# A change to a kernel

A Trainium2 kernel in Tile for eight cores. Each change is traced through the code before it is run; then its result is given, and at the end why.

## The inputs

From the reference program:

~~~python
D_MODEL = 1024
BATCH = 1
SEQ = 2048
DEPTH = 1
CHUNK = 64
EPS = 1e-6
HEAD_DV = 64
MIX_W = D_MODEL
RET_W = MIX_W // 4
GLA_W = MIX_W // 4
HG_W = MIX_W - RET_W - GLA_W
RET_HEADS = RET_W // HEAD_DV
HG_HEADS = HG_W // HEAD_DV
GLA_HEADS = GLA_W // HEAD_DV
RET_DK = 64
HG_DK = 64
GLA_DK = HEAD_DV // 2
RET_KW = RET_HEADS * RET_DK
HG_FD = HG_HEADS * HG_DK
GLA_KW = GLA_HEADS * GLA_DK
GLA_RANK = 16
GLA_GATE_NORM = 16.0
ROPE_BASE = 10000.0
D_FF = 256 * ((8 * D_MODEL // 3 + 255) // 256)
CONV_W = 3
IN_SIZES = (RET_KW, RET_KW, RET_W, RET_W,
            HG_FD, HG_FD, HG_W, HG_W,
            GLA_KW, GLA_KW, GLA_W, GLA_W, GLA_RANK)
N_IN = sum(IN_SIZES)
kernel_name = "hybrid_ret_hgrn2_gla_convffn_adaln"
_drawn_inputs = setup_float32
def setup_float32(seed: int = 0) -> dict:
    key = jax.random.key(0)
    ks = jax.random.split(key, 15)
    f32 = jnp.float32
    def nrm(k, shape, s):
        return jax.random.normal(k, shape, f32) * s
    return {
        "x": nrm(ks[0], (BATCH, SEQ, D_MODEL), 1.0),
        "c": nrm(ks[1], (BATCH, D_MODEL), 1.0),
        "w_in": nrm(ks[2], (DEPTH, D_MODEL, N_IN), D_MODEL ** -0.5),
        "w_gla_up": nrm(ks[3], (DEPTH, GLA_RANK, GLA_KW), GLA_RANK ** -0.5),
        "b_gla": nrm(ks[4], (DEPTH, GLA_KW), 0.01),
        "lb_logits": nrm(ks[5], (DEPTH, HG_FD), 0.5),
        "head_gain": 1.0 + nrm(ks[6], (DEPTH, MIX_W), 0.02),
        "w_out": nrm(ks[7], (DEPTH, MIX_W, D_MODEL), MIX_W ** -0.5),
        "w_ada": nrm(ks[8], (DEPTH, D_MODEL, 6 * D_MODEL), 0.5 * D_MODEL ** -0.5),
        "b_ada": nrm(ks[9], (DEPTH, 6 * D_MODEL), 0.01),
        "w_up": nrm(ks[10], (DEPTH, D_MODEL, 2 * D_FF), D_MODEL ** -0.5),
        "conv_w": nrm(ks[11], (DEPTH, CONV_W, 2 * D_FF), CONV_W ** -0.5),
        "conv_b": nrm(ks[12], (DEPTH, 2 * D_FF), 0.01),
        "w_down": nrm(ks[13], (DEPTH, D_FF, D_MODEL), D_FF ** -0.5),
        "final_gain": 1.0 + nrm(ks[14], (D_MODEL,), 0.02),
    }
def setup_float32(seed=0):
    import zlib
    import numpy as np
    out = dict(_drawn_inputs(seed))
    spreads = {}
    factors = {'b_gla': 25.135,
     'head_gain': 71.122,
     'b_ada': 4.607,
     'conv_b': 106.994,
     'final_gain': 22.307}
    for name, (base, spread) in spreads.items():
        noise = np.random.default_rng([zlib.crc32(name.encode()), seed]).standard_normal(out[name].shape)
        drawn = base * np.exp(spread * noise) if base else spread * noise
        out[name] = __import__('jax').numpy.asarray(drawn.astype(out[name].dtype))
    for name, factor in factors.items():
        out[name] = (out[name] * factor).astype(out[name].dtype)
    return out
def setup_inputs():
    return {k: jnp.asarray(v).astype(jnp.bfloat16) for k, v in setup_float32(0).items()}
~~~

## The kernel

This version passes the check below. Parts that the changes do not touch are left out, as marked.

~~~python
import numpy as np
import ml_dtypes
import concourse.bass as bass
import concourse.tile as tile
from contextlib import ExitStack
from concourse import mybir
from concourse.libnrt import PhysicalAddress, logical_to_physical_core_id
from concourse.kernels.custom_comms.operand import get_peer_info
BF = mybir.dt.bfloat16
F32 = mybir.dt.float32
U16 = mybir.dt.uint16
ACT = mybir.ActivationFunctionType
ALU = mybir.AluOpType
GROUPS = [list(range(8))]
P = 128
T = 256
KT = 8
DFF = 2816
EPS = 1e-6
# ... lines 20 to 25 left out
def _tables():
    i = np.arange(P)
    ident = np.eye(P)
# ... lines 29 to 34 left out
    cbf = np.concatenate([ident, blk, ones, causal, perm], axis=1)
    base = (i[:, None] // 8 == i[None, :] // 8) & (i[None, :] >= i[:, None])
    parts = [base]
    for h in (8, 16, 32):
        odd = i[(i // h) % 2 == 1]
        parts.append((i[:, None] // (2 * h) == odd[None, :] // (2 * h)) & ((i[:, None] // h) % 2 == 0))
    masks = np.concatenate(parts, axis=1).astype(np.uint16)
# ... lines 42 to 70 left out
def kernel(tc, ins, outs):
    ET = mybir.EngineType
    with tc.manual_schedule(engines={ET.PE, ET.Activation, ET.DVE, ET.Pool, ET.SP}):
        _kernel(tc, ins, outs)
def _kernel(tc, ins, outs):
# ... lines 76 to 82 left out
    w_in = ins["w_in"]
    w_up = ins["w_up"]
    w_down = ins["w_down"]
    w_out = ins["w_out"]
    w_ada = ins["w_ada"]
    SYNC = mybir.DependencyInfo(mybir.DependencyClass.Sync, mybir.DependencyReason.DATA)
    with ExitStack() as es:
        cp = es.enter_context(tc.sbuf_pool(name="cp", bufs=1))
        wp = es.enter_context(tc.sbuf_pool(name="wp", bufs=8))
        pes = ExitStack()
        ps = [pes.enter_context(tc.psum_pool(name="ps", bufs=4))]
        mes = ExitStack()
        mp = mes.enter_context(tc.sbuf_pool(name="mp", bufs=1))
        dp = mes.enter_context(tc.sbuf_pool(name="dp", bufs=2))
        cur = [mp]
        def st(shape, dt, name, tag=None):
            return cur[0].tile(shape, dt, name=name, tag=tag or name)
        def ct(shape, dt, name):
            return cp.tile(shape, dt, name=name)
        def mm(name="mmb"):
            return ps[0].tile([P, 512], F32, name=name, tag="mm")
        def acc(name="accb"):
            return ps[0].tile([P, 512], F32, name=name, tag="acc")
        def pair(name="pair"):
            return ps[0].tile([P, 2, 512], F32, name=name, tag="pair", bufs=2)
        V = nc.vector
        A = nc.scalar
        G = nc.gpsimd
        PE = nc.tensor
        S = nc.sync
        def matmul(o, l, r, start=True, stop=True, **kw):
            return PE.matmul(o, lhsT=l, rhs=r, start=start, stop=stop, **kw)
        def wchunk(name):
            return wp.tile([P, KT, 512], BF, name=name, tag="w")
        def flat(ap):
            return ap.rearrange("p a t -> p (a t)")
        def open_collective(dst):
            ces = ExitStack()
            cc = ces.enter_context(tc.collective(replica_groups=GROUPS, shared_outs=[dst], sems=1))
            return ces, cc
        def send_all(ces, cc, dst, src, pat="R p f -> S p R f"):
            (recv,) = cc.sems
            inc = cc.remote_dma_broadcast_einops(dst, src, remote_sem=recv, repeat=pat)
            cc.wait_inc(recv, inc, acquire=[dst])
            ces.close()
            return cc.last_trigger
        xt = ct([P, 2, 1024], BF, "xt")
        cb = ct([P, 640], BF, "cb")
        sm = st([80, P], BF, "sm")
        wadA = st([P, KT, 256], BF, "wadA", "wadA")
        xsrc = ins["x"][0, :, :].rearrange("(t p) d -> t p d", p=P)
        S.dma_start(out=xt[:, 0, :], in_=xsrc[0])
        pid = S.partition_id()
# ... lines 136 to 141 stand in the diff
        G.dma_start(out=sm[8:56, :], in_=ins["b_ada"][0, :].rearrange("(r p) -> r p", p=P))
        G.dma_start(out=sm[56:64, :], in_=ins["head_gain"][0, :].rearrange("(r p) -> r p", p=P))
        G.dma_start(out=sm[64:65, :], in_=ins["b_gla"][0:1, :])
        gup = st([16, P], BF, "gup")
        G.dma_start(out=gup[:], in_=ins["w_gla_up"][0, :, :])
        def load_cols(dst, src, c0, n, eng=S):
            return eng.dma_start(out=dst, in_=src[0, :, c0:c0 + n].rearrange("(k p) c -> p k c", p=P))
        walow = st([P, KT, 16], BF, "walow")
        wc = []
        def load_chunk(parts):
            w = wchunk(f"wc{len(wc)}")
            ds = [load_cols(w[:, :, d0:d0 + n], w_in, c0, n) for (d0, c0, n) in parts]
            wc.append(w)
            return ds[0]
        ident = cb[:, 0:128]
        blk64 = cb[:, 128:256]
        onesm = cb[:, 256:384]
        causal = cb[:, 384:512]
        perm = cb[:, 512:640]
        load_chunk([(0, 1536, 256)])
        eps = ct([P, 1], F32, "eps")
        V.memset(eps[:], EPS)
        onec = st([P, T], BF, "onec")
        V.memset(onec[:], 1.0)
        onef = ct([P, 1], F32, "onef")
        V.memset(onef[:], 1.0)
        A.preload_act_table_set("natural_log_exp_and_others")
        cps = pair("cps")
        cpsb = cps[:, 0, :].bitcast(BF)
        PE.transpose(cpsb[:, 0:8], sm[0:8, :], ident[0:8, 0:8])
        ctx_ = st([P, 8], F32, "ct")
        cex = st([P, 8], F32, "cex")
        cact = st([P, 8], BF, "cact")
        V.tensor_copy(out=ctx_[:], in_=cpsb[:, 0:8])
        A.activation(out=cex[:], in_=cpsb[:, 0:8], func=ACT.Exp, scale=-1.0)
        V.tensor_scalar(out=cex[:], in0=cex[:], scalar1=1.0, scalar2=None, op0=ALU.add)
        V.reciprocal(out=cex[:], in_=cex[:])
        V.tensor_tensor(out=cact[:], in0=ctx_[:], in1=cex[:], op=ALU.mult)
        def mod_slice(wad, n, name):
            pt = mm()
            for c in range(n):
                for k in range(KT):
                    matmul(pt[:, c:c + 1], wad[:, k, c * P:(c + 1) * P], cact[:, k:k + 1], k == 0, k == KT - 1)
            sl = st([P, n], F32, name)
            V.tensor_copy(out=sl[:], in_=pt[:, 0:n])
            return sl
        def warm(n):
            b = mm("warm")
            for _ in range(n):
                matmul(b[:, 0:P], ident, ident)
        sq_j = st([P, 1024], BF, "sq_j", "sj")
        ssx = st([P, 4], F32, "ssx")
        rsx = st([P, 2], F32, "rsx")
        xn = st([P, 2, 1024], BF, "xn", "td")
        def rstd(dst, a, b):
            V.tensor_scalar(out=dst, in0=b, scalar1=1.0 / 1024, scalar2=EPS, op0=ALU.mult, op1=ALU.add)
            A.activation(out=dst, in_=a, func=ACT.Ln, scale=1.0 / 1024, bias=dst)
            A.activation(out=dst, in_=dst, func=ACT.Exp, scale=-0.5)
        def rms_sq(t):
            A.activation(out=sq_j[:, 0:512], in_=xt[:, t, 0:512], func=ACT.Square, accum_out=ssx[:, 2 * t:2 * t + 1])
            V.scalar_tensor_tensor(out=sq_j[:, 512:1024], in0=xt[:, t, 512:1024], scalar=1.0, in1=xt[:, t, 512:1024], op0=ALU.mult, op1=ALU.mult, accum_out=ssx[:, 2 * t + 1:2 * t + 2])
        rms_sq(0)
        rstd(rsx[:, 0:1], ssx[:, 0:1], ssx[:, 1:2])
        rms_sq(1)
        V.tensor_scalar(out=xn[:, 0, :], in0=xt[:, 0, :], scalar1=rsx[:, 0:1], scalar2=None, op0=ALU.mult)
        rstd(rsx[:, 1:2], ssx[:, 2:3], ssx[:, 3:4])
        warm(20)
        mslA = mod_slice(wadA, 2, "mslA")
        warm(8)
        trigA = send_all(*ccA, mallA[:], mslA[:])
        V.tensor_scalar(out=xn[:, 1, :], in0=xt[:, 1, :], scalar1=rsx[:, 1:2], scalar2=None, op0=ALU.mult)
        rot = st([P, 4, 2, T], BF, "rot", "tc")
        wt = ct([P, 40], F32, "wt")
        masks = st([P, 320], U16, "masks")
        first = load_cols(wc[0][:, :, 256:512], w_in, 1792, 256)
        tc.add_manual_dep(first.ins, trigA.ins.name, SYNC, reason="the exchange goes first")
        load_chunk([(0, 3072, 256)])
        load_cols(walow[:], w_in, 3840, 16)
        load_chunk([(0, 1024, 512)])
        S.dma_start(out=cb[:, 128:640], in_=cbf_d[:, 128:640])
        load_chunk([(0, 2048, 512)])
        S.dma_start(out=rot[:].rearrange("p a t c -> p (a t c)"), in_=rot_d[bass.ds(pid, 1), :, :].rearrange("a p c -> p (a c)"))
        load_chunk([(0, 0, 512)])
        load_chunk([(0, 512, 256), (256, 3328, 256)])
        S.dma_start(out=masks[:], in_=masks_d[:, :])
        S.dma_start(out=wt[:], in_=wt_d[bass.ds(pid, 1), :, :].rearrange("a p c -> p (a c)"))
        wadB = wchunk("wadB")
        S.dma_start(out=wadB[:], in_=w_ada[0, :, bass.ds(pid * 512 + 2048, 512)].rearrange("(k p) c -> p k c", p=P))
        load_chunk([(0, 768, 256), (256, 3584, 256)])
        load_chunk([(0, 2560, 512)])
        A.preload_act_table_set("softplus")
        def warm_q(n):
            b = pair("warmq")
            for _ in range(n):
                matmul(b[:, 0, 0:P], ident, ident)
        smp = pair("smp")
        smpb = smp[:, 0, :].bitcast(BF)
        PE.transpose(smpb[:, 0:65], sm[0:65, :], ident[0:65, 0:65])
        par = ct([P, 65], F32, "par")
        V.tensor_copy(out=par[:], in_=smpb[:, 0:65])
        bada = ct([P, 48], F32, "bada")
        V.tensor_copy(out=bada[:], in_=par[:, 8:56])
        V.tensor_scalar(out=bada[:, 8:16], in0=par[:, 16:24], scalar1=1.0, scalar2=None, op0=ALU.add)
        V.tensor_scalar(out=bada[:, 32:40], in0=par[:, 40:48], scalar1=1.0, scalar2=None, op0=ALU.add)
        hgain = par[:, 56:64]
        nbg = st([P, 1], F32, "nbg")
        V.tensor_scalar(out=nbg[:], in0=par[:, 64:65], scalar1=-1.0, scalar2=None, op0=ALU.mult)
        xpb = [mm()[:].bitcast(BF).rearrange("p (k t) -> p k t", k=2 * 2, t=T) for _ in range(4)]
        for t in range(2):
            for k in range(KT):
                PE.transpose(xpb[k // 2][:, k % 2, t * P:(t + 1) * P], xn[:, t, k * P:(k + 1) * P], ident)
        warm_q(8)
        modA = st([P, 16], F32, "modA")
        V.tensor_tensor(out=modA[:], in0=mallA[:].rearrange("p r c -> p (r c)"), in1=bada[:, 0:16], op=ALU.add)
        hT = st([P, KT, T], BF, "hT", "hT")
        for k in (0, 2, 1, 3, 4, 6, 5, 7):
            if k % 4 < 2:
                V.tensor_scalar(out=hT[:, k, :], in0=xpb[k // 2][:, k % 2, :], scalar1=modA[:, 8 + k:9 + k], scalar2=modA[:, k:k + 1], op0=ALU.mult, op1=ALU.add)
            else:
                A.activation(out=hT[:, k, :], in_=xpb[k // 2][:, k % 2, :], func=ACT.Identity, scale=modA[:, 8 + k:9 + k], bias=modA[:, k:k + 1])
        def projT(bank, half, w, c0, m=P):
            for k in range(KT):
                matmul(bank[0:m, half * T:half * T + T], w[:, k, c0:c0 + m], hT[:, k, :], k == 0, k == KT - 1)
        def proj2(w, c0):
            b = mm()
            projT(b, 0, w, c0)
            projT(b, 1, w, c0 + P)
# ... lines 269 to 283 left out
        for g in range(1, 4):
            G.memset(sd[g][:], 0.0)
        uall = st([P, 8, 468], BF, "uall")
        for i in range(2):
            b = mm()
            for k in range(KT):
                for half in range(2):
                    c0 = i * 256 + half * P
                    matmul(b[:, half * T:half * T + T], WHF[:, k, c0:c0 + P], hT[:, k, :], k == 0 and half == 0, k == KT - 1, skip_group_check=True)
            cs = slice(2 * i, 2 * i + 2)
            A.activation(out=flat(sp[:, cs, :]), in_=b[:], func=ACT.Softplus, scale=-1.0)
            A.activation(out=flat(sz[:, cs, :]), in_=b[:], func=ACT.Softplus)
            V.tensor_scalar(out=lf[:, cs, :], in0=sp[:, cs, :], scalar1=-1.0, scalar2=LOGF_FLOOR, op0=ALU.mult, op1=ALU.max)
            for t in range(2 * i, 2 * i + 2):
                V.tensor_tensor_scan(out=cum[:, t, :], data0=onec[:], data1=lf[:, t, :], initial=0.0, op0=ALU.mult, op1=ALU.add)
        b_al = mm()
        projT(b_al, 0, walow, 0, 16)
        al = st([16, T], BF, "al")
        V.tensor_copy(out=al[:], in_=b_al[0:16, 0:T])
        b = proj2(WA, 0)
        V.tensor_copy(out=qt[:, 4, :], in_=b[:, 0:T])
        V.tensor_scalar(out=kt[:, 4, :], in0=b[:, T:2 * T], scalar1=float(32.0 ** -0.5), scalar2=None, op0=ALU.mult)
        b = mm()
        matmul(b[:, 0:T], gup[:], al[:])
        A.activation(out=sp[:, 4, :], in_=b[:, 0:T], func=ACT.Softplus, scale=-1.0, bias=nbg[:])
        A.preload_act_table_set("natural_log_exp_and_others")
        V.tensor_scalar(out=lf[:, 4, :], in0=sp[:, 4, :], scalar1=-1.0 / 16, scalar2=LOGF_FLOOR, op0=ALU.mult, op1=ALU.max)
        V.tensor_tensor_scan(out=cum[:, 4, :], data0=onec[:], data1=lf[:, 4, :], initial=0.0, op0=ALU.mult, op1=ALU.add)
        x2s = cp.tile([P, 5 * T], F32, name="dbase", tag="x2")
        def diff(w, ref, eng, nm, d=None):
            d = dp.tile([P, 5 * T], F32, name="dd" + nm, tag="dd", bufs=3) if d is None else d
            cv = cum[:].rearrange("p a (b w) -> p (a b) w", w=w)
            eng.tensor_tensor(out=d[:].rearrange("p (b w) -> p b w", w=w), in0=cv, in1=cv[:, :, ref:ref + 1].to_broadcast([P, 5 * T // w, w]), op=ALU.subtract)
            return d
        def etile():
            return dp.tile([P, 5 * T], BF, name="ee", tag="ee", bufs=2)
        A.activation(out=flat(kt[:, 0:4, :]), in_=flat(sz[:]), func=ACT.Exp, scale=-1.0)
        d_lv = {}
        d_end = diff(T, T - 1, G, "e")
        d_base = diff(8, 3, V, "b", x2s)
        d_lv[8] = diff(16, 7, V, "8")
        d_lv[64] = diff(128, 63, G, "64")
        ub = st([P, 468], BF, "ub")
        V.tensor_copy(out=ub[:, 448:453], in_=cum[:, :, T - 1])
        V.tensor_tensor(out=ub[:, 453:458], in0=cum[:, :, T - 1], in1=ub[:, 448:453], op=ALU.subtract)
        V.memset(ub[:, 466:468], 0.0)
        def gated_q(i):
            b = proj2(WHQ, i * 256)
            sg = dp.tile([P, 512], F32, name="qsg", tag=f"t{i + 1}", bufs=1)
            A.activation(out=sg[:], in_=b[:], func=ACT.Exp, scale=-1.0)
            A.activation(out=sg[:], in_=sg[:], func=ACT.Ln, bias=onef[:])
            A.activation(out=sg[:], in_=sg[:], func=ACT.Exp, scale=-1.0)
            return b, sg
# ... lines 337 to 339 left out
        def level(h, eng=V):
# ... lines 341 to 355 left out
        def merge_level(dst, src, h, nh):
# ... lines 357 to 361 left out
            else:
                for b in range(64 // h):
                    pp = slice(2 * h * b, 2 * h * b + h)
# ... lines 365 to 367 left out
        def ret_scores(hd):
            pp = halves(hd)
# ... lines 370 to 380 left out
        def hg_base(hd):
            q = pair("hgb")
            pp = halves(hd)
# ... lines 384 to 389 left out
        def hg_level(h):
            for hd in range(2):
                pp = halves(hd)
# ... lines 393 to 397 left out
        def hg_x():
            for hd in range(2):
                pp = halves(hd)
# ... lines 401 to 404 left out
        def gla_base(j):
            q = pair("glb")
            for i in range(2):
                hd = 2 * j + i
                pp = slice(32 * hd, 32 * hd + 32)
# ... lines 410 to 415 left out
        def gla_levels(j):
            q = pair("gll")
            for i in range(2):
                hd = 2 * j + i
                pp = slice(32 * hd, 32 * hd + 32)
# ... lines 421 to 427 left out
        def gate(w, c0, o):
# ... lines 429 to 445 left out
        def rot_sum(r, dst):
            b = mm()
            matmul(b[:], ident, flat(r[:, 0, :, :]), True, False)
# ... lines 449 to 453 left out
        A.activation(out=e[:], in_=d_end[:], func=ACT.Exp, scale=-1.0)
        V.tensor_tensor(out=flat(kd[:, 2:7, :]), in0=kflat, in1=e[:], op=ALU.mult)
        d_lv[128] = diff(256, 127, G, "128")
        gq1 = gated_q(1)
        b0 = values(0, WHI)
        V.tensor_copy(out=vt[:, 0, 256:768], in_=b0[:])
        e = etile()
        A.activation(out=e[:], in_=d_base[:], func=ACT.Exp, scale=-1.0)
        gated_q2(1, *gq1)
        kb = st([P, 5, T], BF, "kb")
        V.tensor_tensor(out=flat(kb[:]), in0=kflat, in1=e[:], op=ALU.mult)
        b1 = values(1, WHI)
        e = etile()
        A.activation(out=e[:], in_=d_base[:], func=ACT.Exp)
        V.tensor_copy(out=vt[:, 1, 256:768], in_=b1[:])
        qb = st([P, 5, T], BF, "qb", "te")
        V.tensor_tensor(out=flat(qb[:]), in0=qflat, in1=e[:], op=ALU.mult)
# ... lines 471 to 476 left out
        for t in range(2):
            for a in range(5):
                PE.transpose(btv[t][:, a, :], kd[:, a + 2, t * P:(t + 1) * P], ident)
# ... lines 480 to 484 left out
        d_lv[16] = diff(32, 15, G, "16")
        A.copy(out=vt[:, 0, 0:256], in_=v0[:, 0:256])
        A.copy(out=vt[:, 0, 768:1024], in_=v0[:, 256:512])
# ... lines 488 to 490 left out
        A.activation(out=e[:], in_=flat(cum[:]), func=ACT.Exp)
        G.tensor_tensor(out=flat(qi[:, 2:7, :]), in0=qflat, in1=e[:], op=ALU.mult)
        v1 = values(1, WV)
        bt2 = mm()
        bt2v = bt2[:].rearrange("p (t a c) -> p t a c", t=2, a=2)
        for t in range(2):
            for a in range(2):
                matmul(bt2v[:, t, a, :], rk[:, 0, a, t * P:(t + 1) * P], ident, True, False)
                matmul(bt2v[:, t, a, :], rk[:, 1, a, t * P:(t + 1) * P], perm, False, True)
        V.tensor_copy(out=kdt[:, :, 0:2, :], in_=bt2v)
        V.tensor_copy(out=vt[:, 1, 0:256], in_=v1[:, 0:256])
        V.tensor_copy(out=vt[:, 1, 768:1024], in_=v1[:, 256:512])
        ubv = ub[:, 0:448].rearrange("p (a c) -> p a c", c=64)
        uh = mm()
# ... lines 505 to 508 left out
        for hd in range(2):
            pp = halves(hd)
            A.copy(out=ubv[pp, 2:6, :], in_=uhv[pp, :, 64 * hd:64 * hd + 64])
        mslB = mod_slice(wadB, 4, "mslB")
        V.tensor_copy(out=ub[:, 458:462], in_=mslB[:])
        V.tensor_tensor(out=ub[:, 462:466], in0=mslB[:], in1=ub[:, 458:462], op=ALU.subtract)
        ur = mm()
# ... lines 516 to 519 left out
        for hd in range(4):
            pp = slice(32 * hd, 32 * hd + 32)
            A.copy(out=ubv[pp, 6, :], in_=ur[pp, 256 + 64 * hd:256 + 64 * hd + 64])
        urv = ur[:, 0:256].rearrange("p (a c) -> p a c", c=P)
        for hd in range(2):
            pp = halves(hd)
            V.tensor_copy(out=ubv[pp, 0:2, :], in_=urv[pp, :, 64 * hd:64 * hd + 64])
        trigU = send_all(*ccU, uall[:], ub[:])
        d_lv[32] = diff(64, 31, G, "32")
        hg_base(1)
        hg_level(8)
        bq = proj2(WR, 0)
        level(16)
        rawq = rot_raw(bq)
        wo = []
        for hf in range(2):
            w = wchunk(f"wo{hf}")
            ld = load_cols(w[:], w_out, hf * 512, 512)
            if hf == 0:
                tc.add_manual_dep(ld.ins, trigU.ins.name, SYNC, reason="the exchange goes first")
            wo.append(w)
        cvr = ct([88, 2, P], BF, "cvr")
        cwv = ins["conv_w"][0, :, :].rearrange("t (f p) -> t f p", p=P)
        S.dma_start(out=cvr[0:44, 0, :], in_=cwv[0])
        S.dma_start(out=cvr[44:88, 0, :], in_=cwv[1])
        S.dma_start(out=cvr[0:44, 1, :], in_=cwv[2])
# ... lines 546 to 555 stand in the diff
        level(128)
        rq = rot_mul(rawq, 0, "t2")
        level(32)
# ... lines 559 to 566 stand in the diff
        G.tensor_tensor(out=lm[:], in0=lg_all[:], in1=wt[:, 16:24].unsqueeze(2).to_broadcast([P, 8, 5]), op=ALU.mult)
        suf = st([P, 8, 5], F32, "suf")
        G.memset(suf[:, 6:8, :], 0.0)
        for r in range(5, -1, -1):
            G.tensor_tensor(out=suf[:, r, :], in0=suf[:, r + 1, :], in1=lm[:, r + 1, :], op=ALU.add)
        G.tensor_tensor(out=suf[:], in0=suf[:], in1=wt[:, 24:32].unsqueeze(2).to_broadcast([P, 8, 5]), op=ALU.add)
        wr = st([P, 8, 7], F32, "wr")
        G.tensor_copy(out=wr[:, :, 0:2], in_=wt[:, 0:16].rearrange("p (r t) -> p r t", t=2))
        modB = ct([P, 32], F32, "modB")
        G.tensor_tensor(out=modB[:].rearrange("p (r c) -> p r c", c=4), in0=uall[:, :, 458:462], in1=uall[:, :, 462:466], op=ALU.add)
        G.tensor_tensor(out=modB[:], in0=modB[:], in1=bada[:, 16:48], op=ALU.add)
        pu = st([P, 7, 7, 64], BF, "pu", "tc")
        def weigh(eng, r0, r1):
            eng.tensor_tensor(out=pu[:, r0:r1], in0=uall[:, r0:r1, 0:448].rearrange("p r (a c) -> p r a c", c=64),
                              in1=wr[:, r0:r1, :].unsqueeze(3).to_broadcast([P, r1 - r0, 7, 64]), op=ALU.mult)
        def rows_diag(c0, name):
            dg = st([P, KT, P], BF, name + "d", {"g1": "wadA"}.get(name))
            G.tensor_tensor(out=dg[:], in0=ident.unsqueeze(1).to_broadcast([P, KT, P]), in1=modB[:, c0:c0 + KT].unsqueeze(2).to_broadcast([P, KT, P]), op=ALU.mult)
            return dg
        def rows(dg, g):
            for hf in range(2):
                b = mm() if g is g1r else acc()
                matmul(b[:], onesm, dg[:, 4 * hf:4 * hf + 4, :].rearrange("p a c -> p (a c)"))
                if g is g1r:
                    A.copy(out=g[:, hf * 512:hf * 512 + 512], in_=b[:])
                else:
                    V.tensor_copy(out=g[:, hf * 512:hf * 512 + 512], in_=b[:])
        g1r = st([P, 1024], BF, "g1r", "td")
        g2r = ct([P, 1024], BF, "g2r")
        def scale_wo(eng, hf, k0, k1):
            eng.tensor_tensor(out=wo[hf][:, k0:k1, :], in0=wo[hf][:, k0:k1, :], in1=g1r[:, hf * 512:hf * 512 + 512].unsqueeze(1).to_broadcast([P, k1 - k0, 512]), op=ALU.mult)
        dg1 = rows_diag(0, "g1")
        hg_level(64)
        A.activation(out=wr[:, :, 2:7], in_=suf[:], func=ACT.Exp)
        A.preload_act_table_set("silu_and_others")
        gate_silu(WG, 0, 0)
        weigh(V, 3, 7)
        weigh(G, 0, 3)
# ... lines 605 to 608 left out
        for k in (4, 6):
            for hf in range(2):
                scale_wo(G, hf, k, k + 2)
# ... lines 612 to 614 left out
        A.activation(out=flat(gt[:, 6:8, :]), in_=flat(gt[:, 6:8, :]), func=ACT.Silu)
# ... lines 616 to 622 left out
        A.preload_act_table_set("natural_log_exp_and_others")
        cvp = mm()
        cvb = cvp[:].bitcast(BF)
        cv = ct([P, 176], F32, "cv")
        for i in range(2):
            PE.transpose(cvb[:, i * 88:i * 88 + 88], cvr[:, i, :], ident[0:88, 0:88])
        V.tensor_copy(out=cv[:], in_=cvb[:, 0:176])
        sps = mm()
        for i, r in enumerate((3, 4, 5, 6, 0, 1, 2)):
            matmul(sps[:, 0:448], ident, flat(pu[:, r, :, :]), i == 0, i == 6)
        spv = sps[:, 0:448].rearrange("p (a c) -> p a c", c=64)
        for hd in range(2):
            pp = halves(hd)
            V.tensor_copy(out=sblk[pp, 0:6, 64 * hd:64 * hd + 64], in_=spv[pp, 0:6, :])
        for hd in range(4):
            pp = slice(32 * hd, 32 * hd + 32)
            A.copy(out=sblk[pp, 6 + hd // 2, 64 * (hd % 2):64 * (hd % 2) + 64], in_=spv[pp, 6, :])
        for hf in range(2):
            scale_wo(V, hf, 0, 4)
        hall = ct([P, 8, 16], BF, "hall")
        ccH = open_collective(hall[:])
        pes.close()
        ps[0] = es.enter_context(tc.psum_pool(name="ps2", bufs=4, reuse_waits="tile"))
# ... lines 646 to 654 left out
        kw = dict(skip_group_check=True)
        o_, sq_, rs_ = {}, {}, {}
        def av(i):
            o_[i] = o = mm("oq")
            for sub in range(2):
                ot = 2 * i + sub
                for hd in range(2):
                    pp = halves(hd)
                    s0, s1, sxx = s_of(ot, hd)
                    vc = ot * P + hd * 64
                    c0 = sub * T
                    matmul(o[pp, c0:c0 + P], vt[:, 0, vc:vc + 64], s0, sub == 0, False, **kw)
                    matmul(o[pp, c0 + P:c0 + T], vt[:, 1, vc:vc + 64], s1, False, False, **kw)
# ... lines 668 to 681 left out
        def onorm2(i):
            on = dp.tile([P, 512], BF, name="on", tag="ee", bufs=2)
            V.tensor_tensor(out=on[:], in0=o_[i][:], in1=rs_[i][:], op=ALU.mult)
            for ot in (2 * i, 2 * i + 1):
                V.scalar_tensor_tensor(out=oT[:, ot, :], in0=on[:, (ot % 2) * T:(ot % 2) * T + T], scalar=hgain[:, ot:ot + 1], in1=gt[:, ot, :], op0=ALU.mult, op1=ALU.mult)
        yo = {}
        def outproj(t, k0, k1):
            for hf in range(2):
                if (t, hf) not in yo:
                    yo[t, hf] = acc() if t else mm("yo0")
                if k0 == k1 or (k0 == 0 and not t):
                    matmul(yo[t, hf][:], ident, xt[:, t, hf * 512:hf * 512 + 512], True, False)
                for k in range(k0, k1):
                    matmul(yo[t, hf][:], oT[:, k, t * P:(t + 1) * P], wo[hf][:, k, :], False, k == KT - 1)
# ... lines 696 to 700 left out
        rows(dg2, g2r)
# ... lines 702 to 719 left out
        x2 = cp.tile([P, 2, 1024], BF, name="x2", tag="x2")
        ss2 = ct([P, 4], F32, "ss2")
        rs2 = ct([P, 2], F32, "rs2")
        sq_j = st([P, 1024], BF, "sq_jb", "sj")
        xn2 = st([P, 2, 1024], BF, "xn2", "ta")
        h2 = ct([P, KT, T + 2], BF, "h2")
        hal = ct([P, KT, 2], BF, "hal")
        def norm2_sq(t, hf):
            A.activation(out=sq_j[:, hf * 512:hf * 512 + 512], in_=yo[t, hf][:], func=ACT.Square, accum_out=ss2[:, 2 * t + hf:2 * t + hf + 1])
        def keep(t, hf):
            V.tensor_copy(out=x2[:, t, hf * 512:hf * 512 + 512], in_=yo[t, hf][:])
        def norm2(t):
            rstd(rs2[:, t:t + 1], ss2[:, 2 * t + 1:2 * t + 2], ss2[:, 2 * t:2 * t + 1])
            A.activation(out=xn2[:, t, 640:1024], in_=x2[:, t, 640:1024], func=ACT.Identity, scale=rs2[:, t:t + 1])
            V.tensor_scalar(out=xn2[:, t, 0:640], in0=x2[:, t, 0:640], scalar1=rs2[:, t:t + 1], scalar2=None, op0=ALU.mult)
        def second_t(t, nd):
            bb = [acc()[:].bitcast(BF).rearrange("p (k c) -> p k c", c=P) for _ in range(2)]
            for k in range(KT):
                g = 0 if k < nd else 1
                PE.transpose(bb[g][:, k, :], xn2[:, t, k * P:(k + 1) * P], ident)
            return bb
        def second_e(t, nd, bb):
            for k in range(KT):
                dst = h2[:, k, 2 + t * P:2 + (t + 1) * P]
                if k < nd:
                    V.tensor_scalar(out=dst, in0=bb[0][:, k, :], scalar1=modB[:, 16 + k:17 + k], scalar2=modB[:, 8 + k:9 + k], op0=ALU.mult, op1=ALU.add)
                else:
                    A.activation(out=dst, in_=bb[1][:, k, :], func=ACT.Identity, scale=modB[:, 16 + k:17 + k], bias=modB[:, 8 + k:9 + k])
# ... lines 748 to 757 left out
        V.tensor_copy(out=hal[:], in_=h2[:, :, T:T + 2])
        trigH = send_all(*ccH, hall[:], flat(hal[:]))
        norm2_sq(0, 1)
        keep(0, 0)
        norm2(0)
        mes.close()
        fp = es.enter_context(tc.sbuf_pool(name="fp", bufs=1, reuse_waits="tile"))
        cur[0] = fp
        dp = es.enter_context(tc.sbuf_pool(name="dp2", bufs=2, reuse_waits="tile"))
        at = st([P, 22, T], BF, "at")
        sq_j = st([P, 1024], BF, "sq_j2")
        wdp = st([P, 22, 1024], BF, "wdn")
        wu = []
        def load_up(c):
            w = wchunk(f"wu{c}")
            ld = load_cols(w[:, :, 0:256], w_up, c * 256, 256)
            if c == 0:
                tc.add_manual_dep(ld.ins, trigU.ins.name, SYNC, reason="the exchange goes first")
            load_cols(w[:, :, 256:512], w_up, DFF + c * 256, 256)
            wu.append(w)
        for c in range(6):
            load_up(c)
        for c in range(11):
            ld = S.dma_start(out=wdp[:, 2 * c:2 * c + 2, :], in_=w_down[0, c * 256:(c + 1) * 256, :].rearrange("(k p) c -> p k c", p=P))
            if c == 0:
                tc.add_manual_dep(ld.ins, trigH.ins.name, SYNC, reason="the exchange goes first")
            if c in (3, 5):
                load_up(6 + c // 5)
# ... lines 786 to 792 stand in the diff
            return yb[t, hf][:]
        def down(t, hf, f0, f1):
            if f0 == 0:
                yb[t, hf] = acc("yb")
                matmul(y(t, hf), ident, x2[:, t, hf * 512:hf * 512 + 512], True, False)
# ... lines 798 to 811 stand in the diff
                matmul(b[:, lo:hi], w[:, k, c0:c0 + P], h2[:, k, lo:hi], k == 0, k == KT - 1)
        def tap2(b, f):
            a_ = dp.tile([P, T], F32, name="cva", tag="cva", bufs=4)
            A.activation(out=a_[:], in_=b[:, 2:T + 2], func=ACT.Identity, scale=cv[:, 88 + f:89 + f], bias=cv[:, 132 + f:133 + f])
            return a_
        def taps01(b, f, a_):
            V.scalar_tensor_tensor(out=a_[:], in0=b[:, 1:T + 1], scalar=cv[:, 44 + f:45 + f], in1=a_[:], op0=ALU.mult, op1=ALU.add)
            o_ = dp.tile([P, T], BF, name="cvo", tag="cvo", bufs=4)
            V.scalar_tensor_tensor(out=o_[:], in0=b[:, 0:T], scalar=cv[:, f:f + 1], in1=a_[:], op0=ALU.mult, op1=ALU.add)
            return o_
        def glu(f, val, gat):
# ... lines 823 to 829 stand in the diff
            for gate in range(2):
                early[f, gate] = mm()
                up(early[f, gate], wu[f // 2], gate, f, P + 2, T + 2)
            if f == 1:
                bb0 = second_t(0, 5)
                second_e(0, 5, bb0)
                A.preload_act_table_set("silu_and_others")
                hm = ct([P, 8, 16], F32, "hm")
                V.tensor_tensor(out=hm[:], in0=hall[:], in1=wt[:, 32:40].unsqueeze(2).to_broadcast([P, 8, 16]), op=ALU.mult)
                hs = ct([P, 16], F32, "hs")
                V.tensor_reduce(out=hs[:], in_=hm[:].rearrange("p r c -> p c r"), op=ALU.add, axis=mybir.AxisListType.X)
                V.tensor_copy(out=h2[:, :, 0:2], in_=hs[:].rearrange("p (k c) -> p k c", c=2))
        for f, lo, hi in ((0, 2, P + 2), (0, 0, 2), (1, 0, P + 2)):
            for gate in range(2):
# ... lines 844 to 850 stand in the diff
                if f < 2:
                    b = early[f, gate]
                else:
                    b = acc() if f == 2 else mm()
                    up(b, w, gate, f, 0, T + 2)
                bs.append(b)
            av_ = tap2(bs[0], f)
            ag_ = tap2(bs[1], 22 + f)
            val = taps01(bs[0], f, av_)
            gat = taps01(bs[1], 22 + f, ag_)
# ... lines 861 to 945 stand in the diff
    return PhysicalAddress.from_phys(logical_to_physical_core_id(logical, node), node_id=node)
~~~

## The check

Each version is built for the chip and then run in the instruction-level simulator with its race detector on. The run must end, and the outputs must be finite and agree with the reference within bounds. A version can fail by a data race, a semaphore race, a deadlock, NaN or inf, wrong values, a read of memory that it has not written, or a refusal by the build. The simulator fills memory that was never written with NaN and refuses most reads of bytes that still belong to an earlier tile. Tile gives a tile its slot at its first write; tiles of one tag take their slots in the order in which the code first writes them, while other ready work may be reordered; a deadlock over slots is found when the kernel is built.

## Change 1, to the kernel above

~~~diff
--- before.py
+++ after.py
@@ -136,6 +136,7 @@
         A.dma_start(out=sm[0:8, :], in_=ins["c"][0, :].rearrange("(r p) -> r p", p=P))
         A.dma_start(out=cb[:, 0:128], in_=cbf_d[:, 0:128])
         A.dma_start(out=xt[:, 1, :], in_=xsrc[1])
+        pidA = A.partition_id()
         ldA = S.dma_start(out=wadA[:], in_=w_ada[0, :, bass.ds(pid * 256, 256)].rearrange("(k p) c -> p k c", p=P))
         mallA = st([P, 8, 2], F32, "mallA")
         ccA = open_collective(mallA[:])
@@ -546,10 +547,13 @@
         S.dma_start(out=cvr[44:88, 1, :], in_=ins["conv_b"][0, :].rearrange("(f p) -> f p", p=P))
         fg = ct([P, 1024], BF, "fg")
         S.dma_start(out=fg[:], in_=ins["final_gain"][:].partition_broadcast(P))
-        fgh = ct([P, 512], BF, "fgh")
-        for h in range(2):
-            S.dma_start(out=fgh[64 * h:64 * h + 64, :], in_=ins["final_gain"][h * 512:h * 512 + 512].partition_broadcast(64))
-        pairm = ct([P, P], F32, "pairm")
+        fgq, ways = {}, {}
+        for n in (64, 32):
+            c = 8 * n
+            fgq[n] = ct([P, c], BF, f"fgq{n}")
+            for h in range(P // n):
+                S.dma_start(out=fgq[n][n * h:n * h + n, :], in_=ins["final_gain"][h * c:h * c + c].partition_broadcast(n))
+            ways[n] = ct([P, P], F32, f"ways{n}")
         def gate_silu(w, c0, o):
             b = proj2(w, c0)
             A.activation(out=flat(gt[:, o:o + 2, :]), in_=b[:], func=ACT.Silu)
@@ -559,8 +563,11 @@
         gate(WG, 256, 6)
         G.memset(sblk[:], 0.0)
         rot_sum(rk, kd[:, 0:2, :])
-        for h in range(2):
-            G.tensor_tensor(out=pairm[:, 64 * h:64 * h + 64], in0=ident[:, 0:64], in1=ident[:, 64:128], op=ALU.add)
+        for n, m in ((64, ident), (32, ways[64])):
+            for h in range(P // n):
+                G.tensor_tensor(out=ways[n][:, n * h:n * h + n], in0=m[:, 0:n], in1=m[:, n:2 * n], op=ALU.add)
+        for n in (64, 32):
+            G.tensor_scalar(out=ways[n][:], in0=ways[n][:], scalar1=1.0 / 1024, scalar2=None, op0=ALU.mult)
         lg_all = st([P, 8, 5], F32, "lg_all")
         G.tensor_tensor(out=lg_all[:], in0=uall[:, :, 448:453], in1=uall[:, :, 453:458], op=ALU.add)
         lm = st([P, 8, 5], F32, "lm")
@@ -786,7 +793,8 @@
         for c in range(8, 11):
             load_up(c)
         every = st([P, 8, 1024], BF, "every")
-        everyq = [st([P, 8, 512], BF, f"everyq{q}") for q in range(2)]
+        QS = ((0, 64), (64, 32), (96, 32))
+        everyq = [st([P, 8, 8 * n], BF, f"everyq{q}") for q, (_, n) in enumerate(QS)]
         TA, TB = 1, 0
         yb = {}
         def y(t, hf):
@@ -798,14 +806,15 @@
             for f in range(f0, f1):
                 matmul(y(t, hf), at[:, f, t * P:(t + 1) * P], wdp[:, f, hf * 512:hf * 512 + 512], False, f == 21)
         def down_q(q, f0, f1):
+            t0, n = QS[q]
             if f0 == 0:
                 yb[q] = acc("yq")
+            tk = slice(TB * P + t0, TB * P + t0 + n)
             for f in range(f0 - (f0 == 0), f1):
-                for h in range(2):
-                    cs = slice(h * 512, h * 512 + 512)
-                    tk = slice(TB * P + q * 64, TB * P + q * 64 + 64)
-                    l, r = (ident[:, q * 64:q * 64 + 64], x2[:, TB, cs]) if f < 0 else (at[:, f, tk], wdp[:, f, cs])
-                    matmul(yb[q][64 * h:64 * h + 64, :], l, r, f < 0, f == 21, skip_group_check=True)
+                for h in range(P // n):
+                    cs = slice(h * 8 * n, h * 8 * n + 8 * n)
+                    l, r = (ident[:, t0:t0 + n], x2[:, TB, cs]) if f < 0 else (at[:, f, tk], wdp[:, f, cs])
+                    matmul(yb[q][n * h:n * h + n, 0:8 * n], l, r, f < 0, f == 21, skip_group_check=True, tile_position=(0, n * h))
         def up(b, w, gate, f, lo, hi):
             c0 = gate * 256 + (f % 2) * P
             for k in range(KT):
@@ -823,7 +832,7 @@
             sg = dp.tile([P, T], BF, name="sg", tag="sg", bufs=2)
             A.activation(out=sg[:], in_=gat[:], func=ACT.Silu)
             V.tensor_tensor(out=at[:, f, :], in0=sg[:], in1=val[:], op=ALU.mult)
-        for c in range(11):
+        for c in (0, 1, 2, 3, 4, 5, 6, 8, 10):
             G.tensor_tensor(out=wdp[:, 2 * c:2 * c + 2, :], in0=wdp[:, 2 * c:2 * c + 2, :], in1=g2r[:].unsqueeze(1).to_broadcast([P, 2, 1024]), op=ALU.mult)
         early = {}
         for f in range(2):
@@ -844,7 +853,7 @@
                 up(early[f, gate], wu[f // 2], gate, f, lo, hi)
         prev = None
         nd = 0
-        for f in range(22):
+        for f in range(20):
             w = wu[f // 2]
             bs = []
             for gate in range(2):
@@ -861,85 +870,155 @@
             if prev is not None:
                 glu(*prev)
             prev = (f, val, gat)
+            if f in (13, 14, 15, 16):
+                k = {13: 14, 14: 15, 15: 18, 16: 19}[f]
+                V.tensor_tensor(out=wdp[:, k, :], in0=wdp[:, k, :], in1=g2r[:], op=ALU.mult)
             lim = f - 1 if f >= 9 else max(0, 2 * f - 9)
             for hf in range(2):
                 if lim > nd:
                     down(TA, hf, nd, lim)
             nd = max(nd, lim)
-        glu(*prev)
-        A.preload_act_table_set("natural_log_exp_and_others")
+        def up_part(f, t):
+            b = mm()
+            for gate in range(2):
+                c0 = gate * 256 + (f % 2) * P
+                for k in range(KT):
+                    matmul(b[:, gate * 256:gate * 256 + P + 2], wu[f // 2][:, k, c0:c0 + P], h2[:, k, t * P:t * P + P + 2], k == 0, k == KT - 1)
+            return b
+        def conv_part(f, b):
+            r = []
+            for gate in range(2):
+                g, c0 = gate * 22 + f, gate * 256
+                a_ = dp.tile([P, T], F32, name="cva", tag="cva", bufs=4)[:, 0:P]
+                A.activation(out=a_, in_=b[:, c0 + 2:c0 + P + 2], func=ACT.Identity, scale=cv[:, 88 + g:89 + g], bias=cv[:, 132 + g:133 + g])
+                r.append(a_)
+            for gate in range(2):
+                g, c0 = gate * 22 + f, gate * 256
+                o_ = dp.tile([P, T], BF, name="cvo", tag="cvo", bufs=4)[:, 0:P]
+                V.scalar_tensor_tensor(out=r[gate], in0=b[:, c0 + 1:c0 + P + 1], scalar=cv[:, 44 + g:45 + g], in1=r[gate], op0=ALU.mult, op1=ALU.add)
+                V.scalar_tensor_tensor(out=o_, in0=b[:, c0:c0 + P], scalar=cv[:, g:g + 1], in1=r[gate], op0=ALU.mult, op1=ALU.add)
+                r[gate] = o_
+            return r
+        def glu_part(f, t, val, gat):
+            sg = dp.tile([P, T], BF, name="sg", tag="sg", bufs=2)[:, 0:P]
+            A.activation(out=sg, in_=gat, func=ACT.Silu)
+            V.tensor_tensor(out=at[:, f, t * P:t * P + P], in0=sg, in1=val, op=ALU.mult)
+        def late(t, first=None):
+            parts = [up_part(f, t) for f in (20, 21)]
+            c20 = conv_part(20, parts[0])
+            if first is not None:
+                glu(*first)
+            c21 = conv_part(21, parts[1])
+            glu_part(20, t, *c20)
+            glu_part(21, t, *c21)
+        late(TA, prev)
+        for hf in range(2):
+            down(TA, hf, 18, 19)
         down_q(0, 0, 4)
         for hf in range(2):
+            down(TA, hf, 19, 20)
+        down_q(0, 4, 8)
+        for hf in range(2):
             down(TA, hf, 20, 22)
-        ss3 = st([P, 4], F32, "ss3")
-        rs3 = st([P, 3], F32, "rs3")
+        ss3 = st([P, 5], F32, "ss3")
+        rs3 = st([P, 4], F32, "rs3")
         fin = st([P, 1024], BF, "fin")
-        finq = [st([P, 512], BF, f"finq{q}") for q in range(2)]
+        finq = [st([P, 8 * n], BF, f"finq{q}") for q, (_, n) in enumerate(QS)]
         od = out[0, :, :].rearrange("(r t p) d -> t p r d", t=2, p=P)
-        oq = out[0, :, :].rearrange("(r t q p) (h d) -> t q h p r d", t=2, q=2, p=64, h=2)
         pre = st([P, 512], F32, "pre")
+        def rpow(rs):
+            G.tensor_scalar(out=rs, in0=rs, scalar1=EPS, scalar2=-0.5, op0=ALU.add, op1=ALU.pow)
         def finish_tile():
             for hf in range(2):
                 cs = slice(hf * 512, hf * 512 + 512)
                 A.activation(out=sq_j[:, cs], in_=y(TA, hf), func=ACT.Square, accum_out=ss3[:, hf:hf + 1])
                 if hf == 0:
                     V.tensor_tensor(out=pre[:], in0=y(TA, hf), in1=fg[:, cs], op=ALU.mult)
-            rstd(rs3[:, 0:1], ss3[:, 1:2], ss3[:, 0:1])
-            A.activation(out=fin[:, 0:512], in_=pre[:], func=ACT.Identity, scale=rs3[:, 0:1])
-            V.scalar_tensor_tensor(out=fin[:, 512:1024], in0=y(TA, 1), scalar=rs3[:, 0:1], in1=fg[:, 512:1024], op0=ALU.mult, op1=ALU.mult)
+            rs = rs3[:, 0:1]
+            G.tensor_scalar(out=rs, in0=ss3[:, 0:1], scalar1=ss3[:, 1:2], scalar2=1.0 / 1024, op0=ALU.add, op1=ALU.mult)
+            rpow(rs)
+            A.activation(out=fin[:, 0:512], in_=pre[:], func=ACT.Identity, scale=rs)
+            V.scalar_tensor_tensor(out=fin[:, 512:1024], in0=y(TA, 1), scalar=rs, in1=fg[:, 512:1024], op0=ALU.mult, op1=ALU.mult)
         def finish_sq(q):
-            A.activation(out=sq_j[:, 0:512], in_=yb[q][:], func=ACT.Square, accum_out=ss3[:, 2 + q:3 + q])
-            preq = dp.tile([P, 512], BF, name="preq", tag="preq", bufs=2)
-            V.tensor_tensor(out=preq[:], in0=yb[q][:], in1=fgh[:], op=ALU.mult)
+            c = 8 * QS[q][1]
+            A.activation(out=sq_j[:, 0:c], in_=yb[q][:, 0:c], func=ACT.Square, accum_out=ss3[:, 2 + q:3 + q])
+            preq = dp.tile([P, 512], BF, name="preq", tag="preq", bufs=3)[:, 0:c]
+            V.tensor_tensor(out=preq, in0=yb[q][:, 0:c], in1=fgq[c // 8][:], op=ALU.mult)
             return preq
         def finish_q(q, preq):
+            n = QS[q][1]
             b = mm()
             rs = rs3[:, 1 + q:2 + q]
-            matmul(b[:, 0:1], pairm[:], ss3[:, 2 + q:3 + q])
-            A.activation(out=rs, in_=b[:, 0:1], func=ACT.Ln, scale=1.0 / 1024, bias=eps[:])
-            A.activation(out=rs, in_=rs, func=ACT.Exp, scale=-0.5)
-            A.activation(out=finq[q][:, 0:160], in_=preq[:, 0:160], func=ACT.Identity, scale=rs)
-            V.tensor_scalar(out=finq[q][:, 160:512], in0=preq[:, 160:512], scalar1=rs, scalar2=None, op0=ALU.mult)
+            matmul(b[:, 0:1], ways[n][:], ss3[:, 2 + q:3 + q])
+            V.tensor_copy(out=rs, in_=b[:, 0:1])
+            rpow(rs)
+            c = 3 * n
+            A.activation(out=finq[q][:, 0:c], in_=preq[:, 0:c], func=ACT.Identity, scale=rs)
+            V.tensor_scalar(out=finq[q][:, c:8 * n], in0=preq[:, c:8 * n], scalar1=rs, scalar2=None, op0=ALU.mult)
         ces = ExitStack()
-        cc = ces.enter_context(tc.collective(replica_groups=GROUPS, shared_outs=[every[:], everyq[0][:], everyq[1][:]], sems=6))
-        def to_rank0(buf, src_t, n):
+        cc = ces.enter_context(tc.collective(replica_groups=GROUPS, shared_outs=[every[:], *(e_[:] for e_ in everyq)], sems=5))
+        def to_rank0(buf, src_t, parts):
             for arm in tc.SwitchCoreId([mybir.EngineType.Pool]):
                 me = arm.logical % 8
                 if me == 0:
                     cc.wait_entry_barrier(synchronizes=[buf[:]])
-                    for half, rs in ((0, (1, 2, 3)), (1, (4, 5, 6, 7))):
+                    for n, rs in parts:
                         total = 0
                         for r in rs:
                             src = _core(arm, arm.logical + r)
                             total += bin(get_peer_info(src, arm.pa).peer_dma_mask).count("1")
-                        cc.wait_inc(cc.sems[2 * n + half], total, acquire=[buf[:, rs[0]:rs[-1] + 1, :]])
+                        cc.wait_inc(cc.sems[n], total, acquire=[buf[:, rs[0]:rs[-1] + 1, :]])
                 else:
+                    (n,) = (n for n, rs in parts if me in rs)
                     peer = get_peer_info(arm.pa, _core(arm, arm.logical - me))
-                    cc.remote_dma(buf[:, me, :], src_t, remote_sem=cc.sems[2 * n + me // 4], pid=peer.peer_pid, routing_id=peer.peer_routing_id, dma_engine_mask=peer.peer_dma_mask)
-        def store_q(q):
-            with tc.If(pid == 0):
-                for r0, r1 in ((0, 1), (1, 4), (4, 8)):
-                    for h in range(2):
-                        pp = slice(64 * h, 64 * h + 64)
-                        src = finq[q][pp, :].unsqueeze(1) if r0 == 0 else everyq[q][pp, r0:r1, :]
-                        S.dma_start(out=oq[TB, q, h][:, r0:r1, :], in_=src)
+                    cc.remote_dma(buf[:, me, :], src_t, remote_sem=cc.sems[n], pid=peer.peer_pid, routing_id=peer.peer_routing_id, dma_engine_mask=peer.peer_dma_mask)
+        def rows_of(q):
+            t0, n = QS[q]
+            return out[0, :, :].rearrange("(r t) (h d) -> h t r d", t=T, d=8 * n)[:, TB * P + t0:TB * P + t0 + n]
+        def store_own(q):
+            o = rows_of(q)
+            S.dma_start(out=o[:, :, 0, :], in_=finq[q][:])
+        def store_part(eng, q, h):
+            n = QS[q][1]
+            eng.dma_start(out=rows_of(q)[h][:, 1:8, :], in_=everyq[q][n * h:n * h + n, 1:8, :])
+        every7 = (1, 2, 3, 4, 5, 6, 7)
         finish_tile()
-        to_rank0(every, fin[:], 0)
+        to_rank0(every, fin[:], ((0, (1, 2, 3)), (1, (4, 5, 6, 7))))
         with tc.If(pid == 0):
             S.dma_start(out=od[TA][:, 0, :], in_=fin[:])
             S.dma_start(out=od[TA][:, 1:4, :], in_=every[:, 1:4, :])
             S.dma_start(out=od[TA][:, 4:8, :], in_=every[:, 4:8, :])
-        down_q(0, 4, 22)
+        late(TB)
+        down_q(0, 8, 22)
         preq = finish_sq(0)
-        down_q(1, 0, 4)
+        down_q(1, 0, 6)
         finish_q(0, preq)
-        to_rank0(everyq[0], finq[0][:], 1)
-        store_q(0)
-        down_q(1, 4, 22)
+        to_rank0(everyq[0], finq[0][:], ((2, every7),))
+        with tc.If(pid == 0):
+            store_own(0)
+            for h in range(2):
+                store_part(S, 0, h)
+        down_q(1, 6, 22)
         preq = finish_sq(1)
+        down_q(2, 0, 6)
         finish_q(1, preq)
-        to_rank0(everyq[1], finq[1][:], 2)
-        store_q(1)
+        to_rank0(everyq[1], finq[1][:], ((3, every7),))
+        with tc.If(pid == 0):
+            store_own(1)
+            for h in range(2):
+                store_part(S, 1, h)
+        down_q(2, 6, 22)
+        preq = finish_sq(2)
+        finish_q(2, preq)
+        to_rank0(everyq[2], finq[2][:], ((4, every7),))
+        with tc.If(pidA == 0):
+            for q in (1, 2):
+                for h in (2, 3):
+                    store_part(A, q, h)
+        with tc.If(pid == 0):
+            store_own(2)
+            for h in range(2):
+                store_part(S, 2, h)
         ces.close()
 def _core(arm, logical):
     node = arm.node_id_4
~~~

### Trace

1. Hunks in order.
 - `pidA = A.partition_id()`: a second core-id register, on ACT.
 - `fgh`, `pairm` become `fgq[64]` [128,512], `fgq[32]` [128,256], `ways[64]`, `ways[32]` (F32 [128,128]).
 - GpSimd fills `ways` and scales it by 1/1024.
 - `everyq` becomes three tiles by `QS` (64, 32, 32 tokens).
 - `down_q` takes n, `P // n` column tiles and `tile_position=(0, n * h)`.
 - GpSimd scales `wdp` for nine of eleven c; VectorE takes k 14, 15, 18, 19.
 - The f loop stops at 19; `late(t)` does f 20 and 21 per token half.
 - `rpow` on GpSimd replaces Ln/Exp; `ss3` is 5 wide, `rs3` 4, `preq` has 3 bufs.
 - The collective has 5 semaphores; stores are split into `store_own` and `store_part`, some on ACT.

2. `ways`. For n=64, `m=ident`: each 64-column block is `ident[:, 0:64] + ident[:, 64:128]`, so element (k,j) is 1 where k%64 == j%64. For n=32, `m=ways[64]`: columns 0:32 plus 32:64 give 1 where k%32 == j%32. Is `ways[64]` scaled before it is summed, making `ways[32]` too small? The multiply by 1/1024 stands in a later loop over both, so each is scaled once.

3. `fgq`. c=8n. n=64: two pieces of 512 gains onto 64 partitions each. n=32: four pieces of 256 onto 32. `finish_sq` indexes `fgq[c // 8]`, that is key n. Names and widths agree.

4. `down_q`. q=0: t0=0, n=64, outputs at partitions 0 and 64. q=1, 2: n=32, outputs at 0, 32, 64, 96, columns 0:256. The residual trip f=-1 uses `ident[:, t0:t0+n]` against `x2[:, 0, cs]`, which yields rows t0..t0+n-1. Does one column tile's `start` wipe another's bits in the same bank? The Trainium skill, under PSUM, gives the zero region as the bank times the 32-partition quadrants written; the column tiles cover disjoint quadrants, so each group keeps its bits. All use the full K rows, so different row tiles do not arise, and `tile_position` equals the output's start partition, among 0/32/64/96.

5. Trips for f. q=0: (0,4) gives -1..3, then (4,8), then (8,22). q=1 and q=2: (0,6) then (6,22). Each ends with f==21 as stop. `at[:, 20:22, 0:128]` is first read by `down_q(0, 8, 22)`, after `late(TB)` writes it.

6. `wdp`. GpSimd's c set covers k 0..13, 16, 17, 20, 21; VectorE covers 14, 15 (f=13, 14) and 18, 19 (f=15, 16). The first use of k=14 is at f=16, where lim=15; k=15 at f=17; k=18 and 19 only after the loop. Every slice is scaled exactly once, ahead of its readers in program order.

7. Loop end. At f=19 `glu(18)` runs, lim=18, and `down(TA)` has done f 0..17. Then `late(TA, prev)` runs `glu(19)` and f 20, 21; `down` follows with 18, 19, then 20..21. No index is skipped or repeated, and f==21 closes the bank.

8. `up_part`. t=1 reads `h2` columns 128..257 of 258; t=0 reads 0..129. Gate 0 fills bank columns 0:130, gate 1 256:386. Does gate 1's `start` hurt gate 0? Gate is the outer loop, so gate 0's eight matmuls are finished; only bits are cleared, not data, and nothing later accumulates there. `conv_part` reads c0+2..c0+130, c0+1.., c0.., all written, with g = 22·gate+f matching `22 + f` in the old calls. Each VectorE op has one PSUM tensor.

9. Tags. `cvo` has four slots: f19's pair and f20's pair fill them. f21's pair would need more. `glu(*first)` stands before `conv_part(21, ...)` and is the last reader of f19's pair, so they free without a cycle. `cva`: f19's pair is last read by its `taps01`, earlier on VectorE. In `late(TB)`, the four `cvo` are those read by TA's `glu_part`s. `sg` rotates over two with readers directly behind.

10. `acc` has four banks: the f==2 pair, the TA pair, then yq0, yq1 in the freed f==2 banks. yq2 needs a TA bank, released by `finish_tile`, which precedes it. `mm` for `parts` and `finish_q` b have their readers right behind. No slot waits on later work.

11. `rpow`. Operands are `rs3` and `ss3`, SBUF; the PSUM sum reaches SBUF first through `V.tensor_copy(out=rs, in_=b[:, 0:1])`, so GpSimd touches no PSUM. For the tile (s0+s1)/1024; for q the 1/1024 is inside `ways`. Then (x+EPS)^-0.5 of a non-negative value: finite. The Trainium skill does not say whether GpSimd takes the pow ALU op; nothing printed forbids it. The removed table preload served Ln and Exp, no longer used here.

12. Semaphores. `every` uses 0 and 1, the q's use 2, 3, 4; five are opened. For the q's, rank 0 waits for the sum over r=1..7 and acquires rows 1:8; each peer picks the one n whose rs holds `me`. No semaphore is shared between buffers. Can rank 0's Pool, blocked in `wait_inc`, starve peers? Peers wait on no result of rank 0's later `rpow`, so the queue drains in order.

13. Stores. `rows_of(q)[h][:, 1:8, :]` is [n,7,8n], the same as `everyq[q][n*h:n*h+n, 1:8, :]`. S covers h 0, 1; A covers h 2, 3 for q 1 and 2. Together with row 0 from `store_own`, every element has one writer. The ACT stores stand after both `to_rank0` calls whose `acquire` covers their bytes, under `pidA`, ACT's own register.

14. `store_own`: the destination is [2,64,512] or [4,32,256], the source [128,512] or [128,256]. The element order is the same: partition n·h+t maps to (h,t). Would the builder refuse the differing ranks? No printed line shows such a check, and the source keeps partitions in dim 0, as the Trainium skill's SBUF page wants. This stays open but unsupported as a fault.

15. Space: `everyq` stays 16 KiB (8+4+4), `finq` stays 2 KiB, `fgq` plus `ways` grow by 1 KiB, `preq` by 1 KiB. The total cannot be formed from the printed lines; growth is small.

16. Weighing: no race, gap or wrong index was found. The riskiest new access is the [h,t,d] store from a [128,d] tile, closed only by equal element order; next is pow on GpSimd. The ACT reads of `everyq` are closed by `acquire=[buf[:, rs[0]:rs[-1] + 1, :]]`. The forecast is a pass, with a build refusal as the main residual risk.

Verdict before the run: it passes the check (chance of passing: 71 in 100).

### Result

The version was refused by the build.

~~~text
AssertionError: tensor_scalar on nc.gpsimd: op0=add and op1=pow must each be one of bypass, add, subtract, mult, max, min, is_equal, is_gt, is_ge, is_le, is_lt, the Pool engine's TENSOR_SCALAR op set (neuron-cc: NCC_IXCG966 "Instruction engine check failed (Pool)"; a bit-vector op pair is a Vector-engine-only form there, NCC_IBIR766). not_equal and the bit-vector ops run on nc.vector.tensor_scalar; divide, pow, mod and abs_max on neither engine's tensor_scalar
~~~

## Trying a fix

The build refuses a `tensor_scalar` on `nc.gpsimd` with `op0=add` and `op1=pow`. Only `rpow` has that pair; its first call is in `finish_tile`, and `finish_q` calls it three more times. Step 11 of the trace left the operation open. The message allows `add` and `mult` on Pool, so the other new GpSimd calls stand, but it bars `pow` from `tensor_scalar` on both engines. Moving the line to `V` would therefore fail too.

A repair has to supply (x+EPS)^-0.5 by another route. ScalarE can do it as Ln with bias `eps[:]`, then Exp with scale -0.5, the pair the change replaced. The change also dropped the table preload and put `late(TB)`, which uses Silu, behind `finish_tile()`. The repair therefore selects the logarithm set before `finish_tile()`, the Silu set before `late(TB)`, and the logarithm set after it.

~~~diff
--- before.py
+++ after.py
@@ -928,5 +928,6 @@
         pre = st([P, 512], F32, "pre")
         def rpow(rs):
-            G.tensor_scalar(out=rs, in0=rs, scalar1=EPS, scalar2=-0.5, op0=ALU.add, op1=ALU.pow)
+            A.activation(out=rs, in_=rs, func=ACT.Ln, bias=eps[:])
+            A.activation(out=rs, in_=rs, func=ACT.Exp, scale=-0.5)
         def finish_tile():
             for hf in range(2):
@@ -983,4 +984,5 @@
             eng.dma_start(out=rows_of(q)[h][:, 1:8, :], in_=everyq[q][n * h:n * h + n, 1:8, :])
         every7 = (1, 2, 3, 4, 5, 6, 7)
+        A.preload_act_table_set("natural_log_exp_and_others")
         finish_tile()
         to_rank0(every, fin[:], ((0, (1, 2, 3)), (1, (4, 5, 6, 7))))
@@ -989,5 +991,7 @@
             S.dma_start(out=od[TA][:, 1:4, :], in_=every[:, 1:4, :])
             S.dma_start(out=od[TA][:, 4:8, :], in_=every[:, 4:8, :])
+        A.preload_act_table_set("silu_and_others")
         late(TB)
+        A.preload_act_table_set("natural_log_exp_and_others")
         down_q(0, 8, 22)
         preq = finish_sq(0)
~~~

No `pow` remains, and both activations already occur in this form in the passing kernel. The input is already a mean of squares, so no 1/1024 is owed. No tile, slot or semaphore is added, so the space total stays. The main risk is a second fault behind the first: the refusal came before `store_own`, whose [h,t,d] destination meets a [128,d] source, and before the ACT stores under `pidA`. A pass is somewhat more likely than not. Chance of passing: 66 in 100.

The patched version was refused by the build.

~~~text
ValueError: tc.If if_I-4853: instruction I-11926 in arm block tile_context_88_test_kernel_if_I-4853_false executes on engine SP, but the condition value is only available on Activation — engines without the condition value skip the If's arms entirely, so this work would never execute and anything synchronizing with it would deadlock at the join. Make the condition value available on SP (e.g. values_load(..., engines=...) or alloc_registers(..., engines=...) that include it), or move this work out of the If.
~~~

### A second try, on top of the first

The run shows the first fault gone: the build gets past `rpow`, and one that it hid now shows. The message names an If whose condition value exists only on Activation, with an instruction on SP in its false arm. The only printed condition read on Activation alone is `pidA == 0`, from `A.partition_id()`. The code writes nothing in that false arm. I-11926 is numbered far above the If, I-4853, so it is likely bookkeeping that the build adds for the arm's four DMAs and puts on SP. SP holds `pid` but not `pidA`, so it would skip the arm. Every other printed `tc.If` tests `pid` and holds only SP DMAs. A repair can give SP the condition. The four stores therefore go to `S` in the last `pid == 0` block, and `pidA` goes. The split by tokens and column pieces stays.

~~~diff
--- before.py
+++ after.py
@@ -137,5 +137,4 @@
         A.dma_start(out=cb[:, 0:128], in_=cbf_d[:, 0:128])
         A.dma_start(out=xt[:, 1, :], in_=xsrc[1])
-        pidA = A.partition_id()
         ldA = S.dma_start(out=wadA[:], in_=w_ada[0, :, bass.ds(pid * 256, 256)].rearrange("(k p) c -> p k c", p=P))
         mallA = st([P, 8, 2], F32, "mallA")
@@ -1016,9 +1015,8 @@
         finish_q(2, preq)
         to_rank0(everyq[2], finq[2][:], ((4, every7),))
-        with tc.If(pidA == 0):
+        with tc.If(pid == 0):
             for q in (1, 2):
                 for h in (2, 3):
-                    store_part(A, q, h)
-        with tc.If(pid == 0):
+                    store_part(S, q, h)
             store_own(2)
             for h in range(2):
~~~

Every If now has its condition and its DMAs on SP, as in the passing kernel. The stores keep their place behind both sends, whose `acquire` covers rows 1:8, and each output element still has one writer. The number of the refused instruction suggests that tracing had reached the end, so the differing ranks in `store_own` are probably accepted. What remains is the first simulation: races and values of the new tail. A pass is likely. Chance of passing: 70 in 100.

The patched version passed the check.

The passing run confirms that both refusals are gone and that the build takes the differing ranks in `store_own`; the version was not run on a chip. The patch cures both faults for the check. It gives up the GpSimd power and the ACT stores with `pidA`. No run tested the three table preloads alone, and none shows what I-11926 was. No other printed place needs mending.

## Why change 1 failed

Two build rules decide, and each comes from its message. Both ops of a GpSimd `tensor_scalar` must be in the Pool engine's `TENSOR_SCALAR` op set, which lacks the power op. Before the change, `rstd` and `finish_q` took Ln and Exp on ScalarE.

The second rule is that an engine without an If's condition value skips its arms, so the build refuses any work for that engine inside them. Before the change, every printed If in the tail read `pid` and stored on SP, so condition and work shared an engine.

On a chip. The build refuses this version, so no program exists and nothing reaches a chip.

The trace in hindsight. Step 11 went wrong. It checked the operands' memory and that the result is finite, then let the op through with "nothing printed forbids it". No printed part of the earlier kernel has a power op in a GpSimd `tensor_scalar`, so the form had nothing to rest on. Step 16 ranked it second, behind the store shape of step 14, which the patched version keeps and which passed.

Step 13 missed the second fault. It took `pidA` as safe because it is "ACT's own register", and weighed the order and the writers of the stores. It did not ask whether every engine that the build uses in the If's arms holds the value.

Step 12 speaks of rank 0's Pool "blocked in `wait_inc`". By default that call executes nothing and holds no engine; later accesses to the acquired rows wait. Its conclusion stands for that reason. The counts in steps 6 and 15 hold on recount.

To carry over. When a change moves a power or another less common ALU op into a GpSimd `tensor_scalar`, check both op0 and op1 against the Pool engine's `TENSOR_SCALAR` op set; `pow` belongs to neither engine's `tensor_scalar`. When it puts work of any kind under an If, or changes an If's condition, check that every engine with work in either arm, work added by the build included, holds the condition value.
